# A change to a kernel

A Trainium2 kernel in raw Bass. Each change is traced through the code before it is run; then its result is given, and at the end why.

## The inputs

From the reference program:

~~~python
D_MODEL = 1024
BATCH = 1
SEQ = 512
DEPTH = 2
DEC_BATCH = 1
DEC_SEQ = 64
PAST_LEN = 1024
CHUNK = 64
N_PREV_CHUNKS = 8
N_BAND = N_PREV_CHUNKS + 1
BAND_ROWS = N_PREV_CHUNKS * CHUNK
D_MIX = D_MODEL
HEADS_A = 8
HEAD_DIM_A = 64
WIDTH_A = HEADS_A * HEAD_DIM_A
HEADS_R = 4
HEAD_DIM_R = 128
WIDTH_R = HEADS_R * HEAD_DIM_R
N_PROJ = 3 * WIDTH_A + 4 * WIDTH_R
REL_CLIP = 2 * CHUNK
D_FF = -(-8 * D_MODEL // (3 * 256)) * 256
ROPE_BASE = 10000.0
RMS_EPS = 1e-6
GN_EPS = 1e-5
NEG_INF = -1e30
kernel_name = "hybrid_band_attn_retention_stream_step"
_drawn_inputs = setup_inputs
def setup_inputs(seed: int = 0) -> dict:
    key = jax.random.key(seed)
    ks = jax.random.split(key, 16)
    a_rows = min(BAND_ROWS, PAST_LEN)
    nrm = lambda k, shape, s: jax.random.normal(k, shape, jnp.float32) * s
    return {
        "x_prompt": nrm(ks[0], (BATCH, SEQ, D_MODEL), 1.0),
        "x_sample": nrm(ks[1], (DEC_BATCH, DEC_SEQ, D_MODEL), 1.0),
        "cache_a_k": nrm(ks[2], (DEPTH, DEC_BATCH, a_rows, HEADS_A, HEAD_DIM_A), 1.0),
        "cache_a_v": nrm(ks[3], (DEPTH, DEC_BATCH, a_rows, HEADS_A, HEAD_DIM_A), 1.0),
        "state_ret": nrm(ks[4], (DEPTH, DEC_BATCH, HEADS_R, HEAD_DIM_R, HEAD_DIM_R), 0.5),
        "norm_mix": 1.0 + nrm(ks[5], (DEPTH, D_MODEL), 0.02),
        "w_in": nrm(ks[6], (DEPTH, D_MODEL, N_PROJ), D_MODEL ** -0.5),
        "q_norm": 1.0 + nrm(ks[7], (DEPTH, HEAD_DIM_A), 0.02),
        "k_norm": 1.0 + nrm(ks[8], (DEPTH, HEAD_DIM_A), 0.02),
        "rel_table": nrm(ks[9], (DEPTH, HEADS_A, 2 * REL_CLIP + 1), 0.1),
        "ret_norm": 1.0 + nrm(ks[10], (DEPTH, WIDTH_R), 0.02),
        "w_out": nrm(ks[11], (DEPTH, D_MIX, D_MODEL), D_MIX ** -0.5),
        "norm_ffn": 1.0 + nrm(ks[12], (DEPTH, D_MODEL), 0.02),
        "w_gate": nrm(ks[13], (DEPTH, D_MODEL, D_FF), D_MODEL ** -0.5),
        "w_up": nrm(ks[14], (DEPTH, D_MODEL, D_FF), D_MODEL ** -0.5),
        "w_down": nrm(ks[15], (DEPTH, D_FF, D_MODEL), D_FF ** -0.5),
    }
def setup_inputs(seed=0):
    import zlib
    import numpy as np
    out = dict(_drawn_inputs(seed))
    spreads = {}
    factors = {'q_norm': 8.0,
     'k_norm': 2.693,
     'rel_table': 4.834,
     'ret_norm': 4.476,
     'norm_ffn': 2.759,
     'cache_a_k': 8.0,
     'cache_a_v': 8.0}
    for name, (base, spread) in spreads.items():
        noise = np.random.default_rng([zlib.crc32(name.encode()), seed]).standard_normal(out[name].shape)
        drawn = base * np.exp(spread * noise) if base else spread * noise
        out[name] = __import__('jax').numpy.asarray(drawn.astype(out[name].dtype))
    for name, factor in factors.items():
        out[name] = (out[name] * factor).astype(out[name].dtype)
    return out
~~~

## The kernel

This version passes the check below. Parts that the changes do not touch are left out, as marked.

~~~python
import concourse.bass as bass
from concourse import mybir
from contextlib import ExitStack
F32 = mybir.dt.float32
F32R = mybir.dt.float32r
ALU = mybir.AluOpType
ACT = mybir.ActivationFunctionType
P = 128
DEPTH = 2
D = 1024
KD = D // P
SEQ, DEC = 512, 64
TOK = SEQ + DEC
HALF = TOK // 2
QT = SEQ // P
TT = QT + 1
HA, DA = 8, 64
HR, DR = 4, 128
WA, WR = HA * DA, HR * DR
CHUNK = 64
REL = 128
DFF = 2816
GROUPS = 2
FT = DFF // P // GROUPS
U_IN = (3 * WA + 4 * WR) // P
U_OUT = D // P
U_LAYER = U_IN + U_OUT + GROUPS * U_OUT
# ... lines 28 to 30 left out
RING = 2
STRIP = 5 * P
LINE = STRIP + P - 1
GAINS = 2 * KD + 2 + WR // P
EV = RING + KD
# ... lines 36 to 47 left out
C_EPS = C_ONE + 1
C_ALL = C_EPS + 2
def gamma(h):
    return 1.0 - 2.0 ** (-5.0 - h)
def tok(t):
    return slice(t * P, t * P + rows(t))
def rows(t):
    return P if t < QT else DEC
# ... lines 56 to 60 left out
    return bass.AP(tensor=ap.tensor, offset=ap.offset + step * (n - 1), ap=dims)
def build(nc, x_prompt, x_sample, cache_k, cache_v, state_in, norm_mix, w_in, q_norm, k_norm, rel_table,
# ... lines 63 to 65 left out
    with ctx:
        ROW = TOK * 4
        base = (nc.sbuf_base + 31) // 32 * 32
        A_X = base
        A_MIX = A_X + KD * ROW
        A_SH = A_MIX + 2 * KD * ROW
        A_W = A_SH + 2 * KD * ROW + 2 * FT * ROW
# ... lines 73 to 77 left out
        def place(name, shape, dt, at):
            return nc.alloc_sbuf_tensor_at(name, shape, dt, offset=at)
        nc.alloc_sbuf_tensor("arena", [P, (A_MISC - base) // 4], F32)
        x = place("x", [P, KD, TOK], F32, A_X)
        mix = place("mix", [P, KD, 2, TOK], F32R, A_MIX)
# ... lines 83 to 107 left out
        st_out = place("st_out", [P, RING, 2, DR], F32, A_SH + 7168)
        stage = place("stage", [P, TT, D], F32, A_SH)
        HROW = HALF * 4
        sums_a = place("sums_a", [P, 4, KH, 2, HALF], F32R, A_SH)
        sums_b = place("sums_b", [P, 3, KH, 2, HALF], F32R, A_MIX)
        A_ACT = A_SH + 2 * KD * ROW
        act = place("act", [P, FT, 2, TOK], F32R, A_ACT)
        ffn_sq = place("ffn_sq", [P, 3, TOK], F32, A_ACT)
        h_f = place("h_f", [P, KH + 2, TOK], F32, A_ACT + 3 * ROW)
        t_f = place("t_f", [P, 4, KH, HALF], F32, A_ACT + (5 + KH) * ROW)
# ... lines 118 to 123 stand in the diff
        A_RAW2 = A_MIX + 2 * KD * ROW - 4 * SLOT
        assert A_LO + 6 * SLOT <= A_ATT and 3 * KH * 2 * HROW <= 2 * KD * ROW - 4 * SLOT
        raw_of = [place(f"raw_of{i}", [P, KD, P], F32, A_W + 2 * SLOT * i) for i in range(RING)]
        hi_of = [place(f"hi_of{i}", [P, KD, P], F32R, A_HI + 4 * SLOT * i) for i in range(RING)]
        lo_of = [place(f"lo_of{i}", [P, KD, P], F32R, A_LO + 4 * SLOT * i) for i in range(RING)]
        DOWN_AT = 6 * SLOT - UNIT
        raw_down = [place(f"raw_down{i}", [P, FT, P], F32, at) for i, at in enumerate((A_RAW2, A_W))]
        hi_down = [place(f"hi_down{i}", [P, FT, P], F32R, A_HI + DOWN_AT * i) for i in range(RING)]
        lo_down = [place(f"lo_down{i}", [P, FT, P], F32R, A_LO + DOWN_AT * i) for i in range(RING)]
# ... lines 133 to 145 left out
        def sb(name, shape, dt=F32):
            return ctx.enter_context(nc.sbuf_tensor(name, shape, dt))
        cst = sb("cst", [P, C_ALL])
        row_f = sb("row_f", [P, TOK])
# ... lines 150 to 154 left out
        o_tok = place("o_tok", [P, RING, TT, P], F32, A_ATT + RING * 2 * SEQ * 4)
        sc_dec = sc.rearrange("p r a b -> p r (a b)")
        strip_odd = place("strip_odd", [P, 2, STRIP], F32, A_STRIP)
        strips = (strip_even, strip_odd)
# ... lines 159 to 165 stand in the diff
        least = sb("least", [P, RING, 2])
        sums = sb("sums", [P, RING, 2])
        rsum = sb("rsum", [P, RING, 2])
        bn = sb("bn", [P, TT, 6])
        mv = sb("mv", [P, TT, 2])
        gnr = sb("gnr", [P, TT])
        gni = sb("gni", [P, TT])
        ps = ctx.enter_context(nc.psum_tensor("ps", [P, 8, 512], F32))
        def sem(name):
            return ctx.enter_context(nc.semaphore(name))
        raw_loaded = [sem(f"raw_loaded{s}") for s in range(RING)]
        hi_done, lo_done, w_used, evacuated = sem("hi_done"), sem("lo_done"), sem("w_used"), sem("evacuated")
        ident_in, const_in, gains_in, gains_ps, gains_set, gain_cur = (sem(n) for n in (
# ... lines 179 to 185 stand in the diff
            "rms_stat", "rms_root", "rms_inv", "rms_bcast", "rms_row"))
        rope_rows = sem("rope_rows")
        qk_masked = sem("qk_masked")
        qk_stat, qk_root, qk_inv, qk_hi, qk_lo, qk_bcast, qk_normed = (sem(n) for n in (
            "qk_stat", "qk_root", "qk_inv", "qk_hi", "qk_lo", "qk_bcast", "qk_normed"))
        ret_ready, tok_ps, tok_evac, g_silu = (sem(n) for n in ("ret_ready", "tok_ps", "tok_evac", "g_silu"))
        ka_out, va_out = sem("ka_out"), sem("va_out")
        strip_loaded = [sem(f"strip_loaded{s}") for s in range(RING)]
        strip_masked = sem("strip_masked")
        kc_loaded = sem("kc_loaded")
        vc_loaded = [sem(f"vc_loaded{s}") for s in range(RING)]
        kct_ps, kct_evac = sem("kct_ps"), sem("kct_evac")
        s_ps, biased, exped, sums_inv, p_scaled, pt_ps, pt_out, pv_done = (sem(n) for n in (
            "s_ps", "biased", "exped", "sums_inv", "p_scaled", "pt_ps", "pt_out", "pv_done"))
        qbd_zero, qbd_ready, spread_in_sb, spread_set = sem("qbd_zero"), sem("qbd_ready"), sem("spread_in_sb"), sem("spread_set")
        ot_out, ot_hi, ot_lo = sem("ot_out"), sem("ot_hi"), sem("ot_lo")
        dmask_loaded = [sem(f"dmask_loaded{s}") for s in range(RING)]
        state_loaded = sem("state_loaded")
        kd_ps, kd_evac, r_ps, decayed, sv_done, qd_ready = (sem(n) for n in (
            "kd_ps", "kd_evac", "r_ps", "decayed", "sv_done", "qd_ready"))
        bn_parts, bn_done, gn_root, gn_inv, gn_normed, or_ps, or_done, or_hi, or_lo = (sem(n) for n in (
            "bn_parts", "bn_done", "gn_root", "gn_inv", "gn_normed", "or_ps", "or_done", "or_hi", "or_lo"))
        st_ps, st_sum, st_swapped, st_done = (sem(n) for n in ("st_ps", "st_sum", "st_swapped", "st_done"))
        st_stored = [sem(f"st_stored{s}") for s in range(RING)]
        gate_silu, act_f, act_hi, act_lo = (sem(n) for n in ("gate_silu", "act_f", "act_hi", "act_lo"))
        h_scaled, h_set, t_set, b_hi, b_lo = (sem(n) for n in ("h_scaled", "h_set", "t_set", "b_hi", "b_lo"))
        pair_loaded = [sem(f"pair_loaded{s}") for s in range(RING)]
        w_summed, f_hi_done, f_lo_done, products = (sem(n) for n in ("w_summed", "f_hi_done", "f_lo_done", "products"))
        p1_out, p15_made, p16_made, c11_out, c12_made, c21_made, c22_made, gate_scaled, down_scaled = (sem(n) for n in (
            "p1_out", "p15_made", "p16_made", "c11_out", "c12_made", "c21_made", "c22_made", "gate_scaled", "down_scaled"))
# ... lines 216 to 221 stand in the diff
        def dense(s):
            return ps[:, 2 * s:2 * s + 2, 0:HALF]
        def halves(ap):
            return ap.rearrange("p (a b) -> p a b", a=2)
        def head_rows(h):
            return slice(DA * (h % 2), DA * (h % 2) + DA)
        def x_count(l, which):
            return U_LAYER * l + (RING if which == 0 else U_IN + EV)
# ... lines 230 to 234 left out
        FIRST_DOWN = U_IN + U_OUT
        BANK_1, BANK_5, BANK_6 = 4, 5, (3, 0)
        OPERAND = {name: (sums_a, i) for i, name in enumerate(("B11", "B21", "B22", "T1"))}
# ... lines 238 to 240 left out
        FACTOR_OF = {"A11": "B11", "A12": "B21", "A22": "T4", "S1": "T1", "S2": "T2", "S3": "T3", "S4": "B22"}
        class Pair:
# ... lines 243 to 253 left out
            def at(self, name):
# ... lines 255 to 279 left out
            return 4 + t % (4 if group < 2 else 3)
        def half_bank(i):
            return i % 2 if i < FIRST_R else 6 + i % 2
# ... lines 283 to 306 stand in the diff
                for s in range(2):
                    load_out(0, s)
                sp.wait_ge(tok_evac, 3 * TT * l + TT)
                sp.dma_start(nv_prompt[l, 0].rearrange("(t p) h d -> p t (h d)", p=P), va[:, 0:QT, :]).then_inc(va_out, 16)
                sp.dma_start(nv_sample[l, 0].rearrange("p h d -> p (h d)"), va[0:DEC, QT, :]).then_inc(va_out, 16)
                for s in range(2):
                    load_out(2, s)
                wait_apart(sp, (evacuated, U_LAYER * l + U_IN + EV + 1))
# ... lines 315 to 321 left out
                for g in range(GROUPS):
# ... lines 323 to 325 left out
                    before = U_LAYER * l + (FIRST_DOWN + U_OUT * (g - 1) + RING)
# ... lines 327 to 330 left out
                    def load_next(n):
                        old = n.prev().prev()
                        wait_apart(sp, (f_lo_done, made + n.prev().at("A22") + 1))
                        wait_apart(sp, (w_summed, summed + old.count(4, 4)))
                        for i, w in enumerate((w_gate, w_up)):
                            load_pair(n, i, w)
                    if g:
                        wait_apart(sp, (lo_done, before + U_OUT))
                        for i, w in enumerate((w_gate, w_up)):
                            load_pair(Pair(0, 0, g), i, w)
                    if g == 0:
                        wait_apart(sp, (w_used, before + U_OUT))
                    else:
                        wait_apart(sp, (lo_done, before + U_OUT - 1))
# ... lines 345 to 356 left out
                    def load_down(c, s):
                        load(s, U_LAYER * l + c + (FIRST_DOWN + U_OUT * g + s),
                             w_down[l].rearrange("(g k p) n -> g p k n", g=GROUPS, p=P)[g, :, :, bass.ds((c + s) * P, P)], raw_down)
                    for s in range(2):
                        wait_apart(sp, (f_lo_done, made + (LAST.at("A22") if s == 0 else G_PROD - 1) + 1))
                        wait_apart(sp, (w_summed, summed + 4 * (FT - 1 + s)))
                        load_down(0, s)
# ... lines 364 to 375 stand in the diff
                sp.wait_ge(st_stored[s], 2 * 16 * HR // RING * DEPTH)
# ... lines 377 to 386 stand in the diff
                    if p >= RING:
                        wait_apart(pool, (biased, NA * l + TT * (p - RING + 1)))
                    for hh in range(2):
                        window = lines[bass.ds(l * HA + 2 * p + hh, 1), 0:STRIP]
                        src = bass.AP(tensor=window.tensor, offset=window.offset, ap=[[1, P], [1, STRIP]])
# ... lines 392 to 409 left out
                wait_apart(pool, (w_used, U_LAYER * l + RING + 1))
# ... lines 411 to 423 left out
                nc.gpsimd.memset(qbd[DA:P, :, 0:DA], 0.0).then_inc(qbd_zero, 1)
# ... lines 425 to 440 left out
        def _(eng):
            def hi(slot, count, n, dst, src):
                eng.wait_ge(raw_loaded[slot], count)
                eng.wait_ge(w_used, n + 1)
                nc.scalar.activation(dst[slot][:], src[slot][:], ACT.Copy).then_inc(hi_done, 1)
            def norm_in(l, which, dst, k):
                eng.wait_ge(evacuated, x_count(l, which) + k + 1)
                nc.scalar.activation(dst[:, k, 0, :], x[:, k, :], ACT.Copy,
                                     scale=gain[:, which * KD + k:which * KD + k + 1]).then_inc(h_hi, 1)
            def square_in(l, which, sq, k):
                eng.wait_ge(evacuated, x_count(l, which) + k + 1)
                nc.scalar.activation(sq[:, k, :], x[:, k, :], ACT.Square).then_inc(sq_done, 1)
            def rms_sqrt(l, which):
# ... lines 454 to 456 left out
                nc.scalar.activation(root[0:DEC, QT:TT], ps[0:DEC, 6, QT:TT], ACT.Sqrt, scale=1.0 / D,
                                     bias=cst[0:DEC, C_EPS:C_EPS + 1]).then_inc(rms_root, 1)
            def tok_copy(l, group, dst, t):
                eng.wait_ge(tok_ps, 3 * TT * l + TT * group + t + 1)
                nc.scalar.activation(dst[0:rows(t), t, :], ps[0:rows(t), tok_bank(group, t), :], ACT.Copy).then_inc(tok_evac, 1)
            at = 0
            for src in (norm_mix, norm_ffn, ret_norm):
                n = DEPTH * src.shape[1] // P
                eng.dma_start(gain_rows[at:at + n, :], src.rearrange("l (k p) -> (l k) p", p=P)).then_inc(gains_in, 16)
                at += n
            for src in (q_norm, k_norm):
                for half in range(2):
# ... lines 469 to 488 stand in the diff
                for n in range(8):
                    if n >= 3:
                        unit_hi(n + 1)
                    eng.wait_ge(evacuated, U_LAYER * l + n + EV + 1)
                    nc.scalar.activation(mix_sq[:, n, :], qk[:, n, :], ACT.Square).then_inc(sq_done, 1)
                unit_hi(9)
                unit_hi(10)
# ... lines 496 to 499 left out
                nc.scalar.activation(qk_root_col[:, SEQ:TOK], ps[:, 7, 0:DEC], ACT.Sqrt, scale=1.0 / DA,
                                     bias=cst[:, C_EPS:C_EPS + 1]).then_inc(qk_root, 1)
# ... lines 502 to 504 left out
                nc.scalar.activation(spread_r[:], spread[:], ACT.Copy).then_inc(spread_set, 1)
                eng.wait_ge(qk_inv, l + 1)
                nc.scalar.activation(qk_hi_row[:], qk_col, ACT.Copy).then_inc(qk_hi, 1)
# ... lines 508 to 518 left out
                def cache_keys(p):
                    eng.wait_ge(kct_ps, HA // 2 * l + p + 1)
                    nc.scalar.activation(kc_t[:], ps[:, 7, :], ACT.Copy).then_inc(kct_evac, 1)
                def attn_out(p):
# ... lines 523 to 525 left out
                    nc.scalar.activation(q_rev[:, p, SEQ:TOK], backwards(ps[:, 7, 0:DEC], DEC), ACT.Copy).then_inc(ot_out, 1)
                def probs_out(k):
# ... lines 528 to 531 left out
                    if t < QT:
                        w = P * (t + 1)
                        nc.scalar.activation(pt[:, k % 2, :, 0:w], ps[:, 4:6, 0:w], ACT.Copy).then_inc(pt_out, 1)
                    else:
                        nc.scalar.activation(pt[:, k % 2, 0, :], ps[:, 4, :], ACT.Copy)
                        nc.scalar.activation(pt[0:DEC, k % 2, 1, 0:P], ps[0:DEC, 5, 0:P], ACT.Copy).then_inc(pt_out, 1)
# ... lines 538 to 658 left out
                for g in range(GROUPS):
# ... lines 660 to 675 left out
                    def act_high(n):
                        wait_apart(eng, (act_f, nth + n.count(1, 1)))
                        nc.scalar.activation(act[:, bass.ds(n.count(1, 0), 1), 0, :].rearrange("p a b -> p (a b)"), work[:, 2, :],
                                             ACT.Copy).then_inc(act_hi, 1)
                    def down_hi(c, s, free=None):
                        if free is not None:
                            eng.wait_ge(products, free)
                        hi(s, 8 * U_LAYER * l + 8 * c + (8 * (FIRST_DOWN + U_OUT * g) + 16),
                           U_LAYER * l + c + (FIRST_DOWN + U_OUT * g + s), hi_down, raw_down)
# ... lines 685 to 724 left out
                    down_hi(0, 0, made + LAST.at("S1") + 1)
                    corner_11(LAST)
                    act_high(LAST.prev())
# ... lines 728 to 740 stand in the diff
                dve.wait_ge(hi_done, n + RING + 1)
                nc.vector.tensor_tensor(dst[slot][:], src[slot][:], high[slot][:].bitcast(F32), ALU.subtract).then_inc(lo_done, 1)
            def projected(n):
                dve.wait_ge(w_used, n + RING + 1)
            def scaled(n, s, dst):
                projected(n)
                nc.vector.tensor_tensor(halves(dst), dense(s), halves(row_f[:]), ALU.mult).then_inc(evacuated, 1)
            def norm_lo(l, which, dst, k):
                dve.wait_ge(h_hi, KD * l + k + 1)
                nc.vector.scalar_tensor_tensor(dst[:, k, 1, :], x[:, k, :], gain[:, which * KD + k:which * KD + k + 1],
                                               dst[:, k, 0, :].bitcast(F32), ALU.mult, ALU.subtract).then_inc(h_lo, 1)
            def add_square(l, which, sq, k):
                dve.wait_ge(sq_done, 3 * KD * l + 2 * KD * which + k + 1)
                if k > 1:
                    dve.wait_ge(sq_sum, 2 * (KD - 1) * l + (KD - 1) * which + k - 1)
                nc.vector.tensor_tensor(sq[:, 0, :], sq[:, 0, :], sq[:, k, :], ALU.add).then_inc(sq_sum, 1)
# ... lines 757 to 760 left out
            def rms_rows(l, which):
                dve.wait_ge(rms_bcast, 2 * l + which + 1)
                nc.vector.tensor_copy(row_f[:, 0:SEQ], ps[:, 7, :])
                nc.vector.tensor_copy(row_f[:, SEQ:TOK], ps[:, 6, P:P + DEC]).then_inc(rms_row, 1)
# ... lines 765 to 770 stand in the diff
            nc.vector.tensor_scalar(line[:, 0:far], line[:, 2 * TOK + 2 * REL:2 * TOK + 2 * REL + 1].to_broadcast([DEPTH * HA, far]),
# ... lines 772 to 803 stand in the diff
                rms_rows(l, 0)
                for n in range(2):
                    scaled(U_LAYER * l + n, n % 2, qk[:, n, :])
                projected(U_LAYER * l + 2)
                nc.vector.tensor_tensor(halves(qk[:, 2, :]), ps[:, 4:6, 0:HALF], halves(row_f[:]), ALU.mult).then_inc(evacuated, 1)
                dve.wait_ge(const_in, 16)
                for dst, table in ((rcos, cos), (rsin, sin)):
                    nc.vector.tensor_tensor(dst[:, 0:SEQ], row_f[:, 0:SEQ], table, ALU.mult)
                    last = nc.vector.tensor_tensor(dst[:, SEQ:TOK], row_f[:, SEQ:TOK], table[:, 0:DEC], ALU.mult)
# ... lines 813 to 822 left out
                nc.vector.tensor_scalar(qk_masked_row, qk_hi_row[:].bitcast(F32), cst[:, C_MASK + 1:C_MASK + 2], None,
                                        ALU.mult).then_inc(qk_masked, 1)
                dve.wait_ge(qk_masked, l + 1)
                nc.vector.scalar_tensor_tensor(qk_part[:], qk_col, cst[:, C_MASK:C_MASK + 1], qk_masked_row,
                                               ALU.mult, ALU.add).then_inc(qk_lo, 1)
                def half_unit(i):
# ... lines 829 to 836 left out
                    if n < FIRST_HALF + 8:
# ... lines 838 to 842 left out
                        nc.vector.tensor_tensor(vt[H:P, 0, c], bank[0:H, :], rsin[0:H, c], ALU.mult).then_inc(out, 1)
                        dve.wait_ge(*(out, U_LAYER * l + n + EV + 1) if half else (out, UNITS_H * l + n - FIRST_HALF + 1))
                        nc.vector.tensor_tensor(dst, dst, vt[:, 0, c], ALU.add).then_inc(ret_ready, 1)
                    else:
# ... lines 847 to 850 left out
                        nc.vector.tensor_tensor(dst, bank, row_f[:, c], ALU.mult).then_inc(out, 1)
# ... lines 852 to 1067 left out
                def weight_sum(g, n, name):
# ... lines 1069 to 1072 left out
                    if not n.first:
                        wait_apart(dve, (f_lo_done, G_PROD * group_no(l, g) + n.prev().at(name) + 1))
# ... lines 1075 to 1088 left out
                for c in range(U_OUT):
# ... lines 1090 to 1098 left out
                    if c == U_OUT - 1:
# ... lines 1100 to 1103 left out
                        sum_lo(0, slice(KH - 1, KH), 2)
# ... lines 1105 to 1108 left out
                            operand_sums_34(c - KH)
                        operand_lo(c)
                        if c:
                            add_late_square(c)
# ... lines 1113 to 1119 stand in the diff
                    first = Pair(0, 0, g)
                    LAST = Pair(0, FT - 1, g)
                    def product_done(n, name):
                        dve.wait_ge(products, made + n.at(name) + 1)
# ... lines 1124 to 1149 left out
                    def corner_21(n):
                        dve.wait_ge(products, made + (n.next().at("A22") + 1 if n is not LAST else G_PROD))
                        nc.vector.tensor_tensor(work[:, 1, 0:HALF], ps[:, BANK_6[n.par], 0:HALF], p1_f[:, n.par, :], ALU.add).then_inc(c21_made, 1)
                    def scale_gate(n):
                        ours(c11_out, n)
                        ours(c12_made, n)
                        nc.vector.tensor_tensor(work[:, 0, :], work[:, 0, :], row_f[:], ALU.mult).then_inc(gate_scaled, 1)
                    def gate_up(n):
# ... lines 1158 to 1162 left out
                        nc.vector.tensor_tensor(work[:, 2, :], work[:, 1, :], work[:, 0, :], ALU.mult).then_inc(act_f, 1)
# ... lines 1164 to 1237 left out
                    def down_lo(c, s):
                        lo(s, U_LAYER * l + c + (FIRST_DOWN + U_OUT * g + s), lo_down, raw_down, hi_down)
                    def add_down(c, s):
                        add_scaled(U_LAYER * l + c + (FIRST_DOWN + U_OUT * g + s), s, c + s,
                                   group_no(l, g) * U_OUT + c + (s + 1))
# ... lines 1243 to 1247 left out
                    down_lo(0, 0)
                    corner_22(LAST)
                    act_low(LAST.prev())
                    corner_12(LAST)
                    scale_gate(LAST)
                    corner_21(LAST)
# ... lines 1254 to 1271 stand in the diff
            def weights(part, slot, nk):
                return ((hi_of, lo_of) if nk == KD else (hi_down, lo_down))[part][slot]
            def passes(bank, slot, k, nk, src):
                for i, (w, part) in enumerate(PASSES):
                    for half in range(2):
                        last = nc.tensor.matmul(ps[:, bank + half, 0:HALF], weights(w, slot, nk)[:, k, :],
                                                src[:, k, part, HALF * half:HALF * half + HALF],
                                                start=k == 0 and i == 0, stop=k == nk - 1 and i == 2)
                return last
            def unit(n, slot, nk, src, ready=None, bank=None, midway=None):
                pe.wait_ge(lo_done, n + RING + 1)
                if bank is None:
                    pe.wait_ge(evacuated, n + EV - 1)
                    bank = 2 * slot
                for k in range(nk):
                    if ready:
                        ready(k)
                    if midway and k == nk // 2:
                        midway()
                    last = passes(bank, slot, k, nk, src)
                last.then_inc(w_used, 1)
            def rms_sums(l, which, sq):
                pe.wait_ge(const_in, 16)
                pe.wait_ge(sq_sum, (KD - 1) * (2 * l + which + 1))
                for t in range(TT):
                    last = nc.tensor.matmul(ps[0:rows(t), 6, t:t + 1], sq[:, 0, tok(t)], cst[:, C_ONE:C_ONE + 1],
                                            start=True, stop=True)
                last.then_inc(rms_stat, 1)
            def rms_spread(l, which):
                pe.wait_ge(rms_inv, 2 * l + which + 1)
                for t in range(TT):
                    r = rows(t)
                    dst = ps[:, 7, tok(t)] if t < QT else ps[:, 6, P:P + DEC]
                    last = nc.tensor.transpose(dst, inv[0:r, t:t + 1].to_broadcast([r, P]), ident[0:r, 0:r])
                last.then_inc(rms_bcast, 1)
            def to_tokens(l, group, tiles, some=range(TT)):
                for t in some:
                    before = [u for u in range(t) if tok_bank(group, u) == tok_bank(group, t)]
                    if before:
                        wait_apart(pe, (tok_evac, 3 * TT * l + TT * group + before[-1] + 1))
                    for j in range(4):
# ... lines 1313 to 1327 stand in the diff
                for t in range(TT):
                    r = rows(t)
# ... lines 1330 to 1338 stand in the diff
                def mix_ready(k):
                    pe.wait_ge(h_lo, KD * l + k + 1)
                def in_units(a, b):
                    with pe.Fori(a // 2, b // 2) as n2:
# ... lines 1343 to 1351 stand in the diff
                in_unit(8, 0)
                pe.wait_ge(const_in, 16)
                pe.wait_ge(sq_done, 3 * KD * l + 2 * KD)
                for part in (slice(0, SEQ), slice(SEQ, TOK)):
                    for i in range(2):
                        for c in range(4):
                            out = ps[SELW * c:SELW * c + SELW, 6, :] if part.stop == SEQ else ps[SELW * c:SELW * c + SELW, 7, 0:DEC]
                            last = nc.tensor.matmul(out, cst[:, C_SEL + SELW * i:C_SEL + SELW * i + SELW],
                                                    mix_sq[:, c + 4 * i, part], start=i == 0, stop=i == 1)
# ... lines 1361 to 1363 left out
                def half_unit(i):
                    n, half = FIRST_HALF + i // 2, i % 2
                    if half == 0:
                        pe.wait_ge(lo_done, U_LAYER * l + n + RING + 1)
                    if i < 2:
                        pe.wait_ge(evacuated, U_LAYER * l + n - 2 + EV + 1)
                    elif half == 0:
                        pe.wait_ge(half_out, UNITS_H * l + n - FIRST_HALF)
                    else:
                        pe.wait_ge(evacuated, U_LAYER * l + n - 1 + EV + 1)
# ... lines 1374 to 1378 left out
                    last.then_inc(w_used if half else half_ps, 1)
# ... lines 1380 to 1387 left out
                for i in range(PRE):
                    half_unit(i)
                    if i == 0:
                        pe.wait_ge(evacuated, U_LAYER * l + 11 + EV + 1)
# ... lines 1392 to 1590 left out
                for g in range(GROUPS):
# ... lines 1592 to 1594 left out
                    before = U_LAYER * l + (FIRST_DOWN + U_OUT * g)
                    def product(n, name, index, bank, start, *waits):
# ... lines 1597 to 1599 left out
                        tile, at = OPERAND[FACTOR_OF[name]]
# ... lines 1601 to 1627 left out
                    def steps(n, after_first=False):
# ... lines 1629 to 1632 left out
                        product(n, "S2", n.at("S2"), bank, True, *waits)
# ... lines 1634 to 1639 left out
                    with pe.Fori(1, FT // 2) as i2:
                        for off in (1, 2):
                            steps(Pair(i2, off, g))
                    corner_product(LAST, G_PROD - 1)
                    def act_ready(k):
                        pe.wait_ge(act_lo, nth + k + 1)
                    pe.wait_ge(c21_made, nth + FT - 1)
# ... lines 1647 to 1665 stand in the diff
    ("nk_sample", (DEPTH, 1, DEC, HA, DA)), ("nv_sample", (DEPTH, 1, DEC, HA, DA)), ("ns_sample", (DEPTH, 1, HR, DR, DR)),
]
def tables():
    import numpy as np
# ... lines 1670 to 1673 left out
    c = np.zeros((P, C_ALL))
# ... lines 1675 to 1707 left out
def kernel(x_prompt, x_sample, cache_a_k, cache_a_v, state_ret, norm_mix, w_in, q_norm, k_norm, rel_table,
# ... lines 1709 to 1713 left out
    const, spread, decay = tables()
# ... lines 1715 to 1724 left out
~~~

## The check

Each version is built for the chip and then run in the instruction-level simulator with its race detector on. The run must end, and the outputs must be finite and agree with the reference within bounds. A version can fail by a data race, a semaphore race, a deadlock, NaN or inf, wrong values, a read of memory that it has not written, or a refusal by the build. The simulator fills memory that was never written with NaN and refuses most reads of bytes that still belong to an earlier tile.

## Change 1, to the kernel above

~~~diff
--- before.py
+++ after.py
@@ -118,6 +118,7 @@
         A_FIRST = A_ACT + (5 + 3 * KH) * ROW
         assert A_FIRST + 2 * KD * P * 4 <= A_ACT + 2 * FT * ROW
         mix_sq = qk_ret
+        next_sq = place("next_sq", [P, KD, TOK], F32, A_SH)
         SLOT = KH * P * 4
         A_HI = A_W + 4 * SLOT
         A_LO = A_HI + 6 * SLOT
@@ -159,7 +160,7 @@
         qd = sb("qd", [P, RING, DEC])
         qk_masked_row, qk_root_col, qk_col = work[:, 0, :], work[:, 1, :], work[:, 2, :]
         gain_rows = pt[0:DEPTH * GAINS, 0, 0, 0:P]
-        gains = sb("gains", [P, DEPTH + 1, GAINS])
+        gains = sb("gains", [P, DEPTH, GAINS])
         gain = sb("gain", [P, GAINS])
         root = sb("root", [P, TT])
         inv = sb("inv", [P, TT])
@@ -179,7 +180,8 @@
             "ident_in", "const_in", "gains_in", "gains_ps", "gains_set", "gain_cur"))
         rel_in, line_made, line_out = sem("rel_in"), sem("line_made"), sem("line_out")
         x_ps, x_tail = sem("x_ps"), sem("x_tail")
-        x_in = [sem(f"x_in{s}") for s in range(2)]
+        x_in = [sem(f"x_in{s}") for s in range(KD // 2)]
+        warm_set = sem("warm_set")
         h_hi, h_lo, sq_done, sq_sum = sem("h_hi"), sem("h_lo"), sem("sq_done"), sem("sq_sum")
         half_ps, half_out = sem("half_ps"), sem("half_out")
         rms_stat, rms_root, rms_inv, rms_bcast, rms_row = (sem(n) for n in (
@@ -216,6 +218,7 @@
         passed = {e.engine: sem(f"passed_{i}") for i, e in enumerate((nc.gpsimd, nc.scalar, nc.vector, nc.tensor, nc.sync))}
         y_ps, y_out = sem("y_ps"), sem("y_out")
         y_copied = [sem(f"y_copied{i}") for i in range(2)]
+        y_last = sem("y_last")
         block = ctx.enter_context(nc.Block())
         ident = cst[:, C_ID:C_ID + P]
         cos, sin = cst[:, C_COS:C_COS + SEQ], cst[:, C_SIN:C_SIN + SEQ]
@@ -283,24 +286,27 @@
         @block.sync
         def _(sp):
             sp.dma_start(cst[:, C_ID:C_ID + P], const[:, C_ID:C_ID + P]).then_inc(ident_in, 16)
-            for s in range(2):
-                c = slice(D // 2 * s, D // 2 * s + D // 2)
-                sp.dma_start(stage[:, 0:QT, c], x_prompt[0].rearrange("(t p) d -> p t d", p=P)[:, :, c]).then_inc(x_in[s], 16)
-                sp.dma_start(stage[0:DEC, QT, c], x_sample[0][:, c]).then_inc(x_in[s], 16)
             def load(slot, n, src, dst, also=0):
                 sp.wait_ge(hi_done, n + 1 + also)
                 sp.wait_ge(lo_done, n + 1 + also)
                 sp.dma_start(dst[slot][:], src).then_inc(raw_loaded[slot], 16)
+            def load_in(l, c, s, also=0):
+                load(s, U_LAYER * l + c + s,
+                     w_in[l].rearrange("(k p) n -> p k n", p=P)[:, :, bass.ds((c + s) * P, P)], raw_of, also)
+            for s in range(KD // 2):
+                c = slice(2 * P * s, 2 * P * s + 2 * P)
+                sp.dma_start(stage[:, 0:QT, c], x_prompt[0].rearrange("(t p) d -> p t d", p=P)[:, :, c]).then_inc(x_in[s], 16)
+                sp.dma_start(stage[0:DEC, QT, c], x_sample[0][:, c]).then_inc(x_in[s], 16)
+                if s == 0:
+                    load_in(0, 0, 0, also=1)
             for l in range(DEPTH):
-                def load_in(c, s, also=0):
-                    load(s, U_LAYER * l + c + s,
-                         w_in[l].rearrange("(k p) n -> p k n", p=P)[:, :, bass.ds((c + s) * P, P)], raw_of, also)
-                load_in(0, 0, also=1)
-                load_in(0, 1)
+                if l:
+                    load_in(l, 0, 0, also=1)
+                load_in(l, 0, 1)
                 with sp.Fori(1, U_IN // 2) as c2:
                     c = 2 * c2
                     for s in range(2):
-                        load_in(c, s)
+                        load_in(l, c, s)
                 def load_out(c, s):
                     load(s, U_LAYER * l + FIRST_OUT + c + s,
                          w_out[l].rearrange("(k p) n -> p k n", p=P)[:, :, bass.ds((c + s) * P, P)], raw_of)
@@ -364,12 +370,13 @@
                     with sp.Fori(1, U_OUT // 2) as c2:
                         for s in range(2):
                             load_down(2 * c2, s)
-            for t in range(TT):
-                for copied in y_copied:
-                    sp.wait_ge(copied, t + 1)
-                dst = y_prompt[0, tok(t), :] if t < QT else y_sample[0]
-                sp.dma_start(dst, stage[0:rows(t), t, :]).then_inc(y_out, 16)
-            sp.wait_ge(y_out, 16 * TT)
+            for c in range(KD):
+                cols = slice(P * c, P * c + P)
+                sp.wait_ge(y_copied[0], c + 1)
+                sp.dma_start(y_prompt[0].rearrange("(t p) d -> p t d", p=P)[:, :, cols], stage[:, 0:QT, cols]).then_inc(y_out, 16)
+                sp.wait_ge(*(y_copied[1], c + 1) if c + 1 < KD else (y_last, 1))
+                sp.dma_start(y_sample[0][:, cols], stage[0:DEC, QT, cols]).then_inc(y_out, 16)
+            sp.wait_ge(y_out, 2 * 16 * KD)
             sp.wait_ge(ka_out, 32 * DEPTH)
             sp.wait_ge(va_out, 32 * DEPTH)
             for s in range(RING):
@@ -377,10 +384,10 @@
         @block.gpsimd
         def _(pool):
             pool.dma_start(work[0:DEPTH * HA, 2, 0:2 * REL + 1], rel_table.rearrange("l h r -> (l h) r")).then_inc(rel_in, 16)
+            pool.wait_ge(raw_loaded[0], 16)
+            pool.dma_start(cst[:, P:C_ALL], const[:, P:C_ALL]).then_inc(const_in, 16)
             pool.wait_ge(line_made, 1)
             pool.dma_start(lines[:, 0:LINE], work[0:DEPTH * HA].rearrange("p a b -> p (a b)")[:, 0:LINE]).then_inc(line_out, 16)
-            pool.wait_ge(raw_loaded[0], 16)
-            pool.dma_start(cst[:, P:C_ALL], const[:, P:C_ALL]).then_inc(const_in, 16)
             pool.wait_ge(line_out, 16)
             for l in range(DEPTH):
                 def load_strips(p):
@@ -469,20 +476,23 @@
                     eng.dma_start(gain_rows[at:at + DEPTH, DA * half:DA * half + DA], src).then_inc(gains_in, 16)
                 at += DEPTH
             eng.sem_inc(hi_done, RING)
+            def in_hi(l, n):
+                hi(n % 2, 16 * (U_LAYER // 2) * l + 16 * (n // 2 + 1), U_LAYER * l + n, hi_of, raw_of)
             for k in range(KD):
                 eng.wait_ge(x_ps, k + 1)
                 nc.scalar.activation(x[:, k, SEQ:TOK], ps[:, 5 + 2 * (k % 2), 0:DEC], ACT.Copy).then_inc(x_tail, 1)
-            eng.wait_ge(x_tail, KD)
+                if k == 0:
+                    eng.wait_ge(gain_cur, 1)
+                if k == 1:
+                    in_hi(0, 0)
+                eng.wait_ge(x_tail, k + 1)
+                norm_in(0, 0, mix, k)
+            in_hi(0, 1)
+            for k in range(KD):
+                square_in(0, 0, mix_sq, k)
             for l in range(DEPTH):
                 def unit_hi(n):
-                    hi(n % 2, 16 * (U_LAYER // 2) * l + 16 * (n // 2 + 1), U_LAYER * l + n, hi_of, raw_of)
-                unit_hi(0)
-                eng.wait_ge(gain_cur, l + 1)
-                for k in range(KD):
-                    norm_in(l, 0, mix, k)
-                unit_hi(1)
-                for k in range(KD):
-                    square_in(l, 0, mix_sq, k)
+                    in_hi(l, n)
                 unit_hi(2)
                 rms_sqrt(l, 0)
                 unit_hi(3)
@@ -728,13 +738,34 @@
                     silu(LAST)
                     act_high(LAST)
                     down_hi(0, 1, made + LAST.at("S4") + 1)
-                    with eng.Fori(1, U_OUT // 2) as c2:
-                        for s in range(2):
-                            down_hi(2 * c2, s)
-            for t in range(TT):
-                eng.wait_ge(y_ps, t + 1)
-                nc.scalar.activation(stage[0:rows(t), t, 0:D // 2], ps[0:rows(t), 2 * (t % 2), :],
-                                     ACT.Copy).then_inc(y_copied[0], 1)
+                    if g + 1 < GROUPS:
+                        with eng.Fori(1, U_OUT // 2) as c2:
+                            for s in range(2):
+                                down_hi(2 * c2, s)
+                        continue
+                    def y_copy(c):
+                        b, cols = 4 + 2 * (c % 2), slice(P * c, P * c + P)
+                        eng.wait_ge(y_ps, c + 1)
+                        nc.scalar.activation(stage[:, 0:QT, cols], ps[:, b, :].rearrange("p (t n) -> p t n", t=QT),
+                                             ACT.Copy).then_inc(y_copied[0], 1)
+                        if c + 1 < KD:
+                            nc.scalar.activation(stage[0:DEC, QT, cols], ps[0:DEC, b + 1, 0:P], ACT.Copy).then_inc(y_copied[1], 1)
+                    for c in range(U_OUT):
+                        if c + 2 < U_OUT:
+                            down_hi(c // 2 * 2 + 2, c % 2)
+                        if l + 1 < DEPTH:
+                            if c == 0:
+                                eng.wait_ge(gain_cur, l + 2)
+                            norm_in(l + 1, 0, mix, c)
+                            square_in(l + 1, 0, next_sq, c)
+                            if c == U_OUT - 2:
+                                in_hi(l + 1, 0)
+                        elif c:
+                            y_copy(c - 1)
+                    if l + 1 < DEPTH:
+                        in_hi(l + 1, 1)
+                    else:
+                        y_copy(U_OUT - 1)
         @block.vector
         def _(dve):
             def lo(slot, n, dst, src, high):
@@ -765,6 +796,31 @@
                 dve.wait_ge(rms_row, 2 * l + which + 1)
             dve.sem_inc(lo_done, RING)
             dve.sem_inc(evacuated, RING)
+            nc.vector.memset(row_f[:], 0.0).then_inc(warm_set, 1)
+            def in_lo(l, n):
+                lo(n % 2, U_LAYER * l + n, lo_of, raw_of, hi_of)
+            dve.wait_ge(gains_ps, 1)
+            at = 0
+            for dst, n, factor in ((0, KD, 1.0), (KD, KD, 1.0), (2 * KD + 2, WR // P, 1.0),
+                                   (2 * KD, 1, -(DA ** -0.5)), (2 * KD + 1, 1, 1.0)):
+                cols = ps[:, 2, at:at + DEPTH * n].rearrange("p (l g) -> p l g", l=DEPTH)
+                last = nc.vector.tensor_scalar(gains[:, 0:DEPTH, dst:dst + n], cols, factor, None, ALU.mult)
+                at += DEPTH * n
+            last.then_inc(gains_set, 1)
+            dve.wait_ge(gains_set, 1)
+            nc.vector.tensor_copy(gain[:], gains[:, 0, :]).then_inc(gain_cur, 1)
+            dve.wait_ge(gain_cur, 1)
+            for k in range(KD):
+                dve.wait_ge(x_ps, k + 1)
+                nc.vector.tensor_copy(x[:, k, 0:SEQ], ps[:, 4 + 2 * (k % 2), :]).then_inc(evacuated, 1)
+                if k:
+                    if k == 2:
+                        in_lo(0, 0)
+                    norm_lo(0, 0, mix, k - 1)
+            norm_lo(0, 0, mix, KD - 1)
+            in_lo(0, 1)
+            for k in range(1, KD):
+                add_square(0, 0, mix_sq, k)
             dve.wait_ge(rel_in, 16)
             line = work[0:DEPTH * HA].rearrange("p a b -> p (a b)")
             far = LINE - (2 * REL - 1)
@@ -772,32 +828,9 @@
                                     -1.0, None, ALU.mult)
             nc.vector.tensor_scalar(line[:, far:LINE], backwards(line[:, 2 * TOK + 1:2 * TOK + 2 * REL], 2 * REL - 1),
                                     -1.0, None, ALU.mult).then_inc(line_made, 1)
-            nc.vector.memset(gains[:, DEPTH, :], 0.0)
-            for k in range(KD):
-                b = 4 + 2 * (k % 2)
-                if k == KD // 2:
-                    dve.wait_ge(gains_ps, 1)
-                    at = 0
-                    for dst, n, factor in ((0, KD, 1.0), (KD, KD, 1.0), (2 * KD + 2, WR // P, 1.0),
-                                           (2 * KD, 1, -(DA ** -0.5)), (2 * KD + 1, 1, 1.0)):
-                        cols = ps[:, 0, at:at + DEPTH * n].rearrange("p (l g) -> p l g", l=DEPTH)
-                        last = nc.vector.tensor_scalar(gains[:, 0:DEPTH, dst:dst + n], cols, factor, None, ALU.mult)
-                        at += DEPTH * n
-                    last.then_inc(gains_set, 1)
-                    dve.wait_ge(gains_set, 1)
-                    nc.vector.tensor_copy(gain[:], gains[:, 0, :]).then_inc(gain_cur, 1)
-                dve.wait_ge(x_ps, k + 1)
-                nc.vector.tensor_copy(x[:, k, 0:SEQ], ps[:, b, :]).then_inc(evacuated, 1)
             for l in range(DEPTH):
                 def unit_lo(n):
-                    lo(n % 2, U_LAYER * l + n, lo_of, raw_of, hi_of)
-                dve.wait_ge(gain_cur, l + 1)
-                unit_lo(0)
-                for k in range(KD):
-                    norm_lo(l, 0, mix, k)
-                unit_lo(1)
-                for k in range(1, KD):
-                    add_square(l, 0, mix_sq, k)
+                    in_lo(l, n)
                 unit_lo(2)
                 rms_invert(l, 0)
                 unit_lo(3)
@@ -1113,7 +1146,8 @@
                     if c == U_OUT - 2:
                         first_pair_lo(0, FIRST_PAIRS[0][2:4])
                 dve.wait_ge(h_set, KD * l + KD)
-                nc.vector.tensor_copy(gain[:], gains[:, bass.ds(l + 1, 1), :].rearrange("p a b -> p (a b)")).then_inc(gain_cur, 1)
+                if l + 1 < DEPTH:
+                    nc.vector.tensor_copy(gain[:], gains[:, l + 1, :]).then_inc(gain_cur, 1)
                 for g in range(GROUPS):
                     made = G_PROD * group_no(l, g)
                     nth = FT * group_no(l, g)
@@ -1254,18 +1288,30 @@
                     gate_up(LAST)
                     act_low(LAST)
                     down_lo(0, 1)
-                    add_down(0, 0)
-                    with dve.Fori(1, U_OUT // 2) as c2:
-                        c = 2 * c2
-                        down_lo(c, 0)
-                        add_down(c - 2, 1)
-                        down_lo(c, 1)
-                        add_down(c, 0)
-                    if g + 1 == GROUPS:
-                        add_down(U_OUT - 2, 1)
-            for t in range(TT):
-                dve.wait_ge(y_ps, t + 1)
-                nc.vector.tensor_copy(stage[0:rows(t), t, D // 2:D], ps[0:rows(t), 2 * (t % 2) + 1, :]).then_inc(y_copied[1], 1)
+                    if g + 1 < GROUPS:
+                        add_down(0, 0)
+                        with dve.Fori(1, U_OUT // 2) as c2:
+                            c = 2 * c2
+                            down_lo(c, 0)
+                            add_down(c - 2, 1)
+                            down_lo(c, 1)
+                            add_down(c, 0)
+                        continue
+                    for c in range(U_OUT):
+                        add_down(c // 2 * 2, c % 2)
+                        if c + 2 < U_OUT:
+                            down_lo(c // 2 * 2 + 2, c % 2)
+                        if l + 1 < DEPTH:
+                            if c == U_OUT - 2:
+                                in_lo(l + 1, 0)
+                            norm_lo(l + 1, 0, mix, c)
+                            if c + 1 == U_OUT:
+                                in_lo(l + 1, 1)
+                            if c:
+                                add_square(l + 1, 0, next_sq, c)
+            c = KD - 1
+            dve.wait_ge(y_ps, KD)
+            nc.vector.tensor_copy(stage[0:DEC, QT, P * c:P * c + P], ps[0:DEC, 5 + 2 * (c % 2), 0:P]).then_inc(y_last, 1)
         @block.tensor
         def _(pe):
             PASSES = ((0, 0), (0, 1), (1, 0))
@@ -1313,15 +1359,17 @@
                         last = nc.tensor.transpose(ps[0:rows(t), tok_bank(group, t), P * j:P * j + P], tiles[:, j, tok(t)], ident)
                     last.then_inc(tok_ps, 1)
             pe.sem_inc(w_used, RING)
+            pe.wait_ge(warm_set, 1)
+            for i in range(8):
+                nc.tensor.matmul(ps[:, 7, 0:2 * P], row_f[:, 0:P], row_f[:, 0:2 * P], start=True, stop=True)
             pe.wait_ge(ident_in, 16)
-            for k in range(KD):
+            pe.wait_ge(gains_in, 16 * 7)
+            n = DEPTH * GAINS
+            nc.tensor.transpose(ps[:, 2, 0:n], gain_rows, ident[0:n, 0:n]).then_inc(gains_ps, 1)
+            def x_tiles(k):
                 b = 4 + 2 * (k % 2)
-                if k == KD // 2:
-                    pe.wait_ge(gains_in, 16 * 7)
-                    n = DEPTH * GAINS
-                    nc.tensor.transpose(ps[:, 0, 0:n], gain_rows, ident[0:n, 0:n]).then_inc(gains_ps, 1)
-                if k % (KD // 2) == 0:
-                    pe.wait_ge(x_in[k // (KD // 2)], 32)
+                if k % 2 == 0:
+                    pe.wait_ge(x_in[k // 2], 32)
                 if k >= 2:
                     pe.wait_ge(evacuated, RING + k - 1)
                     pe.wait_ge(x_tail, k - 1)
@@ -1330,9 +1378,15 @@
                     dst = ps[:, b, tok(t)] if t < QT else ps[:, b + 1, 0:DEC]
                     last = nc.tensor.transpose(dst, stage[0:r, t, P * k:P * k + P], ident[0:r, 0:r])
                 last.then_inc(x_ps, 1)
-            pe.wait_ge(gains_set, 1)
-            pe.wait_ge(evacuated, EV)
-            pe.wait_ge(x_tail, KD)
+            for k in range(3):
+                x_tiles(k)
+            pe.wait_ge(lo_done, RING + 1)
+            for k in range(KD):
+                pe.wait_ge(h_lo, k + 1)
+                last = passes(0, 0, k, KD, mix)
+                if k + 3 < KD:
+                    x_tiles(k + 3)
+            last.then_inc(w_used, 1)
             for l in range(DEPTH):
                 def in_unit(n, slot, ready=None):
                     unit(U_LAYER * l + n, slot, KD, mix, ready)
@@ -1343,9 +1397,10 @@
                         n = 2 * n2
                         for s in range(2):
                             in_unit(n + s, s)
-                in_unit(0, 0, mix_ready)
+                if l:
+                    in_unit(0, 0, mix_ready)
                 in_unit(1, 1)
-                rms_sums(l, 0, mix_sq)
+                rms_sums(l, 0, next_sq if l else mix_sq)
                 unit(U_LAYER * l + 2, 0, KD, mix, bank=4, midway=lambda: rms_spread(l, 0))
                 in_unit(3, 1)
                 in_units(4, 8)
@@ -1647,19 +1702,27 @@
                     unit(before, 0, FT, act, act_ready)
                     pe.wait_ge(c21_made, nth + FT)
                     unit(before + 1, 1, FT, act)
-                    with pe.Fori(1, U_OUT // 2) as c2:
-                        c = 2 * c2
-                        for s in range(2):
-                            unit(U_LAYER * l + c + (FIRST_DOWN + U_OUT * g + s), s, FT, act)
-            pe.wait_ge(evacuated, DEPTH * U_LAYER + EV)
-            for t in range(TT):
-                if t >= 2:
-                    for copied in y_copied:
-                        pe.wait_ge(copied, t - 1)
-                for k in range(KD):
-                    b = 2 * (t % 2) + k // 4
-                    last = nc.tensor.transpose(ps[0:rows(t), b, P * (k % 4):P * (k % 4) + P], x[:, k, tok(t)], ident)
-                last.then_inc(y_ps, 1)
+                    if (l + 1, g + 1) < (DEPTH, GROUPS):
+                        with pe.Fori(1, U_OUT // 2) as c2:
+                            c = 2 * c2
+                            for s in range(2):
+                                unit(U_LAYER * l + c + (FIRST_DOWN + U_OUT * g + s), s, FT, act)
+                        continue
+                    def y_tiles(c):
+                        b = 4 + 2 * (c % 2)
+                        pe.wait_ge(evacuated, before + EV + c + 1)
+                        if c >= 2:
+                            for copied in y_copied:
+                                pe.wait_ge(copied, c - 1)
+                        for t in range(TT):
+                            dst = ps[:, b, tok(t)] if t < QT else ps[0:DEC, b + 1, 0:P]
+                            last = nc.tensor.transpose(dst, x[:, c, tok(t)], ident)
+                        last.then_inc(y_ps, 1)
+                    y_tiles(0)
+                    for c in range(2, U_OUT):
+                        unit(before + c, c % 2, FT, act)
+                        y_tiles(c - 1)
+                    y_tiles(U_OUT - 1)
 OUTPUTS = [
     ("y_prompt", (1, SEQ, D)), ("y_sample", (1, DEC, D)),
     ("nk_prompt", (DEPTH, 1, SEQ, HA, DA)), ("nv_prompt", (DEPTH, 1, SEQ, HA, DA)), ("ns_prompt", (DEPTH, 1, HR, DR, DR)),
~~~

### Trace

1. The diff in order.
- `next_sq` is added at A_SH. `gains` loses its third row. `x_in` grows to 4 semaphores; `warm_set` and `y_last` are new.
- sync: x loads in four column blocks, with layer 0's unit-0 weights after the first block. `load_in` takes `l`. y leaves by column block.
- gpsimd: the const DMA moves ahead of `line_made`.
- scalar: layer-0 norms fold into the x loop. In layer 0 the next layer's norms, squares and first weights run inside the last down loop; in layer 1 that loop runs y copies.
- vector: `row_f` memset, gains from bank 2, and the same folding. The final gain copy is dropped. One last y copy is added.
- tensor: warm-up matmuls in bank 7, gains transposed to bank 2, x tiles interleaved with unit 0, y transposes interleaved with down units in banks 4 to 7.

2. Constants: U_IN = 28, U_OUT = 8, U_LAYER = 52, RING = 2, EV = 10, ROW = 2304, SLOT = 2048. `next_sq` is 18432 bytes. `stage` is 20480 and `sums_a` 36864, both from A_SH. The SBUF total shrinks by one row of `gains`. Counting the printed `sem` calls gives about 125 before and 129 after.

3. Does the start deadlock? sync loads unit 0 with `also=1`, needing hi_done and lo_done at 2. Both come from the `sem_inc` of RING, which wait for nothing. PE needs `warm_set`, `ident_in`, and 7*16 on `gains_in` (3 + 4 DMAs). DVE waits `gains_ps`, sets gains, then `gain_cur` = 1. `x_tiles(2)` needs evacuated 3 and x_tail 1, the first copies of each engine. Scalar at k=1 runs `in_hi(0, 0)` (w_used 1, present). DVE at k=2 runs `in_lo(0, 0)` after x_ps 3, so lo_done reaches 3 and PE proceeds. Pass k=0 needs h_lo 1, given at DVE k=1. `x_tiles(3)` needs evacuated 4 and x_tail 2, given. Pass 2 needs h_lo 3, issued at DVE k=3 after x_ps 4, which PE already gave. The last tile, `x_tiles(7)`, follows pass 4. No cycle.

4. Are PSUM banks safe at the start? Unit 0 accumulates in banks 0 and 1; x transposes use 4 to 7. By the Trainium skill's PSUM page a starting matmul clears bits only in its own bank, so the interleaving does not disturb the sums. Gains sit in bank 2. Unit 1 writes bank 2 after `evacuated >= 10`, which DVE reaches after reading the gains. Unit 2 has `bank=4` and skips the evacuated wait, and the removed `evacuated, EV` and `x_tail, KD` waits had covered it. `rms_sums` comes first on PE and waits sq_sum 7, which needs all squares, issued on scalar after its x_tail waits. That closes banks 4 to 7.

5. The warm-up reads `row_f`, written whole by the memset that raises `warm_set`. Its bank 7 output is never read; `x_tiles(1)` overwrites columns 0:64 on the same engine, then `rms_spread` writes again. `rms_rows` rewrites `row_f` only after `rms_bcast` from PE. Closed.

6. Are x and gain ready? `norm_in(0,0,mix,k)` waits x_tail k+1, gain_cur 1 and evacuated 3+k. `norm_lo` waits h_hi k+1, so it inherits all three. The squares still follow `norm_in(7)`, so `qk_ret` is not touched before all of `stage` has been read.

7. Const and line: const waits only for `raw_loaded[0] >= 16`, satisfied early. `line_made` now comes after the squares on DVE, and those need neither. The later writers of `work` must wait for `line_out`; that line is not printed. The new order gives no completion of the line DMA through const_in.

8. Overlapped tail of layer 0, counts. add_down(c) of group 1 is unit 44+c and brings evacuated to 55+c. `x_count(1,0)+c+1` = 52+2+c+1 = 55+c. It matches for c = 0, 3 and 7. h_hi and h_lo use 8+c+1; sq_done uses 24+c+1 after 24 per layer. sq_sum for k=2 needs 15, already 14+1.

9. Does writing `mix` early hit live data? `sums_b` covers 27648 bytes, mix k = 0 to 5. `raw_down[0]` starts at 36864−8192 = 28672 and ends at 34304, inside k = 6 and 7. The last slot-0 down unit is 50 (c=6), read by `down_hi(6,0)` and `down_lo(6,0)` at c=4. `norm_in(1,0,mix,6)` waits evacuated 61, which waits w_used of unit 50, which waits its lo_done, which waits hi. So the raw bytes are consumed. `sums_b` is read by products issued earlier on PE than unit 44; matmuls complete in order per the TensorE page, and evacuated 55 follows w_used. Closed.

10. Weights of layer 1: raw_of0 and raw_of1 overlap raw_down[1] (5632 bytes from A_W). Load n=52 waits for 54 on both counters: RING + units 0..51. Unit 51 is converted at c=5 on both engines, so the load can start and scalar's `in_hi(1,0)` at c=6 does not block. It also needs w_used 53, unit 50. Of the down weights, writing `hi_of[0]` and `lo_of[0]` overlaps only hi_down[0] and lo_down[0], freed by unit 50. `in_hi(1,1)` waits w_used 54, unit 51. raw_loaded[0] target: 416+16 = 432, 26 loads per layer plus one. Closed.

11. Gain: the layer-1 copy raises gain_cur to 2 during layer 0; scalar waits `l + 2` = 2. DVE has no such wait now, but its `norm_lo` follows h_hi from scalar. `gains[:, l + 1, :]` is guarded by `l + 1 < DEPTH`, in bounds with two rows.

12. `next_sq`: written from evacuated 55 on, after all products reading `sums_a`. It is read by DVE and by `rms_sums` after unit 53. Could a layer-1 write into A_SH come earlier? Evacuations of layer 1 need `rms_rows`, thus rms_stat. The pool wait `(w_used, U_LAYER * l + RING + 1)` is met after unit 52 alone, before `rms_sums`. What the pool loads next, and where, is left out. This is the only edge the printed lines leave open.

13. y tail: before = 96. `y_tiles(c)` waits 107+c, matching add_down(c). y_tiles(0) runs after unit 97, so `down_hi(2,1)` (w_used 100) is free, and scalar's `y_copy(0)` follows. y_tiles(2) waits both copies at 1. y_tiles(7) waits 6 on each; y_copied[1] reaches 7. The last sample tile is copied by DVE from bank 7, while scalar reads bank 6. Banks 4 to 7 have no down unit, and the LAST corner reads precede `act_lo`, which unit 96 needs. `stage` overwrites `sums_a` after the products.

14. Output: sync waits y_copied[0] c+1, y_copied[1] c+1 up to c=6, then `y_last`. 16 DMAs give 256 = `2 * 16 * KD`. Transposes take x [128, 64] to ps[0:64, 0:128], with legal shapes.

15. Weighing: every count and overlap that is printed closes. The riskiest access is the early `norm_in(l + 1, 0, mix, c)` over raw_down[0], closed by `evacuated, x_count(l, which) + k + 1`. The leftover risk is a hidden pool write into A_SH during the life of `next_sq`, which would be a data race. The forecast is a pass.

Verdict before the run: it passes the check (chance of passing: 75 in 100).

### Result

The version passed the check. It also gave the right result on a Trainium2 chip.

## Why change 1 passed

A near version failed with a semaphore race:

~~~text
SemaphoreRace: DVE (I-7410) increments semaphore 227:y_copied1 from 7 to 8 and is not ordered after SP (I-788)'s wait for it >= 7, which can be met by Activation (I-3300) (incremented it to 7) and also by this update: on hardware the wait may pass after either.
~~~

From that version to this one:

~~~diff
--- before.py
+++ after.py
@@ -219,4 +219,5 @@
         y_ps, y_out = sem("y_ps"), sem("y_out")
         y_copied = [sem(f"y_copied{i}") for i in range(2)]
+        y_last = sem("y_last")
         block = ctx.enter_context(nc.Block())
         ident = cst[:, C_ID:C_ID + P]
@@ -374,5 +375,5 @@
                 sp.wait_ge(y_copied[0], c + 1)
                 sp.dma_start(y_prompt[0].rearrange("(t p) d -> p t d", p=P)[:, :, cols], stage[:, 0:QT, cols]).then_inc(y_out, 16)
-                sp.wait_ge(y_copied[1], c + 1)
+                sp.wait_ge(*(y_copied[1], c + 1) if c + 1 < KD else (y_last, 1))
                 sp.dma_start(y_sample[0][:, cols], stage[0:DEC, QT, cols]).then_inc(y_out, 16)
             sp.wait_ge(y_out, 2 * 16 * KD)
@@ -1311,5 +1312,5 @@
             c = KD - 1
             dve.wait_ge(y_ps, KD)
-            nc.vector.tensor_copy(stage[0:DEC, QT, P * c:P * c + P], ps[0:DEC, 5 + 2 * (c % 2), 0:P]).then_inc(y_copied[1], 1)
+            nc.vector.tensor_copy(stage[0:DEC, QT, P * c:P * c + P], ps[0:DEC, 5 + 2 * (c % 2), 0:P]).then_inc(y_last, 1)
         @block.tensor
         def _(pe):
~~~

The weakest place is the y tail, where the last sample tile is copied by the Vector engine and the other seven by the Scalar engine. DVE waits only `dve.wait_ge(y_ps, KD)`. PE raises `y_ps` to 8 after `y_tiles(7)`, whose wait is `y_copied` at 6 on each semaphore, so nothing orders DVE's copy after the scalar's seventh sample copy.

In the near version both engines incremented `y_copied[1]`. SP's wait for 7, meant for column block 6, could be met by six scalar increments plus DVE's. That is what the message names: DVE's increment is "not ordered after" SP's wait for `>= 7`, which "can be met by Activation" and also by that update. SP could then send block 6 of the sample output from `stage` before the scalar engine had written it; that stale read was not run.

This version gives DVE its own `y_last` and has SP wait `(y_last, 1)` for the last block. `y_copied[1]` then has one incrementing engine and ends at 7, so each wait has one meaning. The deciding rule, that a wait must not be reachable by an increment ordered after neither the wait nor the increments it counted, is the one behind the message. The version passed the simulator and, separately, on the chip.

The trace in hindsight. The forecast was right. Steps 13 and 14 hold the decisive facts: "`y_tiles(7)` waits 6 on each; y_copied[1] reaches 7", and SP takes `y_last` for the last block. They never say why a separate semaphore is used, and step 15 ranks the early `norm_in` writes as riskiest instead. Step 12 is false: "This is the only edge the printed lines leave open". Step 7 already left another open, whether later writers of `work` wait for `line_out`. Steps 7 and 12 rest on left-out lines, as does step 13's claim that the LAST corner reads precede `act_lo`. The pass settles the doubts of 7 and 12 for the checker.

To carry over. When a change moves one of a semaphore's increments to a second engine, check whether that increment can arrive before the increments that an earlier count's wait counts; here PE's wait of 6 left the seventh and eighth copies unordered, and giving the moved copy its own semaphore cures that, as would a wait for the increments before it.
